# A change to a kernel

A Trainium2 kernel in Tile for eight cores. Each change is traced through the code before it is run; then its result is given, and at the end why.

## The inputs

From the reference program:

~~~python
D_MODEL = 1024
BATCH = 1
SEQ = 256
DEPTH = 2
CHUNK = 64
Q_BLOCK = 128
SSD_HEADS = 16
SSD_HEAD_DIM = 64
SSD_INNER = SSD_HEADS * SSD_HEAD_DIM
SSD_GROUPS = 2
SSD_STATE = 128
SSD_CONV = 4
SSD_CONV_DIM = SSD_INNER + 2 * SSD_GROUPS * SSD_STATE
SB_HEADS = 8
SB_HEAD_DIM = 64
SB_WIDTH = SB_HEADS * SB_HEAD_DIM
MLA_HEADS = 8
MLA_Q_RANK = 256
MLA_KV_RANK = 128
MLA_NOPE = 64
MLA_ROPE = 32
MLA_V = 64
ROPE_THETA = 10000.0
FOX_HEADS = 8
FOX_HEAD_DIM = 64
FOX_WIDTH = FOX_HEADS * FOX_HEAD_DIM
EVEN_IN = SSD_INNER + SSD_CONV_DIM + SSD_HEADS + 3 * SB_WIDTH
EVEN_OUT = SSD_INNER + SB_WIDTH
ODD_IN = MLA_Q_RANK + MLA_KV_RANK + MLA_ROPE + 3 * FOX_WIDTH + FOX_HEADS
ODD_OUT = MLA_HEADS * MLA_V + FOX_WIDTH
MOE_GROUPS = 4
MOE_EXPERTS_PER_GROUP = 4
MOE_EXPERTS = MOE_GROUPS * MOE_EXPERTS_PER_GROUP
MOE_TOP_K = 2
MOE_FF = 256
DEEPNORM_ALPHA = (2.0 * DEPTH) ** 0.25
DEEPNORM_BETA = (8.0 * DEPTH) ** -0.25
LN_EPS = 1e-5
RMS_EPS = 1e-6
N_EVEN = (DEPTH + 1) // 2
~~~

The reference program's inputs, by name, type and shape, before any split over the cores:

~~~text
x: bfloat16 [1, 256, 1024]
ev_w_in: bfloat16 [1, 1024, 4112]
ev_conv_w: bfloat16 [1, 4, 1536]
ev_conv_b: bfloat16 [1, 1536]
ev_dt_bias: bfloat16 [1, 16]
ev_a_log: bfloat16 [1, 16]
ev_d_skip: bfloat16 [1, 16]
ev_norm_g: bfloat16 [1, 1024]
ev_w_out: bfloat16 [1, 1536, 1024]
od_w_in: bfloat16 [1, 1024, 1960]
od_q_norm_g: bfloat16 [1, 256]
od_w_q_up: bfloat16 [1, 256, 768]
od_kv_norm_g: bfloat16 [1, 128]
od_w_kv_up: bfloat16 [1, 128, 1024]
od_f_bias: bfloat16 [1, 8]
od_w_out: bfloat16 [1, 1024, 1024]
ln1_g: bfloat16 [2, 1024]
ln1_b: bfloat16 [2, 1024]
ln2_g: bfloat16 [2, 1024]
ln2_b: bfloat16 [2, 1024]
moe_w_group: bfloat16 [2, 1024, 4]
moe_b_group: bfloat16 [2, 4]
moe_w_expert: bfloat16 [2, 1024, 16]
moe_b_expert: bfloat16 [2, 16]
moe_w_gate: bfloat16 [2, 16, 1024, 256]
moe_w_up: bfloat16 [2, 16, 1024, 256]
moe_w_down: bfloat16 [2, 16, 256, 1024]
~~~

## The kernel

This version passes the check below. Parts that the changes do not touch are left out, as marked.

~~~python
import math
import ml_dtypes
import numpy as np
from concourse import mybir, bass
AF = mybir.ActivationFunctionType
ALU = mybir.AluOpType
AX = mybir.AxisListType
BF = mybir.dt.bfloat16
F32 = mybir.dt.float32
RG = [list(range(8))]
NEG = -1.0e30
ALPHA = 4.0 ** 0.25
DBG = None
def input_shard_spec():
    c = ("core_a", "core_b", "hbm")
    return {
        "moe_w_gate": (None, c, None, None),
        "moe_w_up": (None, c, None, None),
        "moe_w_down": (None, c, None, None),
        "od_w_q_up": (None, None, c),
        "od_w_kv_up": (None, None, c),
    }
# ... lines 23 to 25 left out
        for ct, j in enumerate((r, 8 + r // 4, 10 + r // 4)):
# ... lines 27 to 38 left out
def kernel(tc, ins, outs):
    nc = tc.nc
    V, S, G, T = nc.vector, nc.scalar, nc.gpsimd, nc.tensor
    out = outs[0]
    sel_np, selg_np, rope_np = _consts()
    MSC = 1.0 / math.sqrt(96.0)
    d_sel, d_selg = nc.inline_tensor(sel_np, name="cst_s"), nc.inline_tensor(selg_np, name="cst_g")
    d_rope = nc.inline_tensor(rope_np, name="cst_r")
    ET = mybir.EngineType
    NOSYNC = mybir.DependencyInfo(mybir.DependencyClass.NoSync, mybir.DependencyReason.DATA)
    SYNC = mybir.DependencyInfo(mybir.DependencyClass.Sync, mybir.DependencyReason.DATA)
    def dep(a, b, info=NOSYNC):
        tc.add_manual_dep(a.ins, b.ins.name, info, reason="order")
    phase = {"pre": None, "acts": []}
    def act_set(name):
        p = S.preload_act_table_set(name)
        for a in phase["acts"]:
            dep(p, a)
        phase["pre"], phase["acts"] = p, []
    def A(o, i, func, **kw):
        r = S.activation(o, i, func, **kw)
        if phase["pre"] is not None:
            dep(r, phase["pre"])
        phase["acts"].append(r)
        return r
    opened = {}
    def mm(o, l, r, start, stop):
        q0, n = o.base_partition(), o.shape[0]
        quads = range(q0 // 32, (q0 + n + 31) // 32)
        have = opened.setdefault(o.name, {})
        first = [q for q in quads if q not in have]
        assert not first or len(first) == len(quads)
        i = T.matmul(o, lhsT=l, rhs=r, start=bool(first), stop=stop, skip_group_check=True)
        for q in quads:
            if first:
                have[q] = i
            else:
                dep(i, have[q])
        return i
    with tc.sbuf_pool(name="sb", bufs=1) as pool, tc.sbuf_pool(name="rot", bufs=2) as rot, tc.psum_pool(name="ps", bufs=7) as psp, tc.psum_pool(name="pw", bufs=1) as pwp, tc.manual_schedule(engines={ET.PE, ET.SP}):
        cnt = [0]
        def sb(shape, dt=BF, name=None):
            cnt[0] += 1
            return pool.tile(shape, dt, name=f"{name or 't'}_{cnt[0]}")
        def tmp(shape, dt, tag):
            cnt[0] += 1
            return rot.tile(shape, dt, name=f"{tag}_{cnt[0]}", tag=tag)
        def ps(shape=(128, 512), dt=F32):
            cnt[0] += 1
            return psp.tile(list(shape), dt, name=f"p_{cnt[0]}", tag="bank")
        wt = sb([128, 512], BF, "wt")
        V.memset(wt[:], 0.0)
        pwt = pwp.tile([128, 512], F32, name="pwt")
        def warm(n):
            for _ in range(n):
                T.matmul(pwt[:], lhsT=wt[:, 0:128], rhs=wt[:], start=True, stop=True, skip_group_check=True)
# ... lines 95 to 99 left out
        one_b = sb([128, 128], BF, "one_b")
        G.memset(one_b[:], 1.0)
        def mask(o, src, cmp, fill, sgn):
            G.affine_select(out=o, in_=src, pattern=[[sgn, 128]], compare_op=cmp, fill=fill, base=0, channel_multiplier=-sgn)
        cb = sb([128, 768], BF, "cb")
        ident, neg_strict, neg_causal, neg_causal_r = (cb[:, 128 * i_:128 * i_ + 128] for i_ in range(4))
        TRI = cb[:, 512:768]
# ... lines 107 to 113 left out
        NTRI = sb([128, 256], BF, "NTRI")
# ... lines 115 to 129 left out
        W = ins["ev_w_in"][0].rearrange("(k p) f -> p k f", p=128)
        wtm = sb([128, 8, 66], BF, "wtm")
        wcv = pool.tile([128, 3, 8, 128], BF, name="wcv", tag="win")
# ... lines 133 to 155 left out
        wo0y = pool.tile([128, 8, 1024], BF, name="wo0y", tag="wo")
# ... lines 157 to 159 left out
        mg, mu, md = [], [], []
        for l in range(2):
            mg.append(pool.tile([128, 2, 8, 256], BF, name=f"mg{l}", tag=f"mg{l}"))
            mu.append(pool.tile([128, 2, 8, 256], BF, name=f"mu{l}", tag=f"mu{l}"))
            md.append(pool.tile([128, 2, 2, 1024], BF, name=f"md{l}", tag=f"md{l}"))
        def load_wo0():
            wo = ins["ev_w_out"][0]
            nc.sync.dma_start(out=wo0s[:], in_=wo[1024:1536].rearrange("(k p) f -> p k f", p=64))
            load_wo0y(0)
        def load_wo0y(q):
            return nc.sync.dma_start(out=wo0y[:, 2 * q:2 * q + 2], in_=ins["ev_w_out"][0][256 * q:256 * q + 256].rearrange("(k p) f -> p k f", p=128))
        def load_router(l):
            r = [nc.sync.dma_start(out=wr[:, l, :, 0:4], in_=ins["moe_w_group"][l].rearrange("(k p) e -> p k e", p=128))]
            nc.sync.dma_start(out=wr[:, l, :, 4:20], in_=ins["moe_w_expert"][l].rearrange("(k p) e -> p k e", p=128))
            nc.sync.dma_start(out=br[:, l, 0:4], in_=ins["moe_b_group"][l:l + 1, :])
            nc.sync.dma_start(out=br[:, l, 4:20], in_=ins["moe_b_expert"][l:l + 1, :])
            return r
        def load_gu(l, es=(0, 1), part=0):
            r = []
            for e in es:
                if part in (0, 1):
                    r.append(nc.sync.dma_start(out=mg[l][:, e], in_=ins["moe_w_gate"][l, e].rearrange("(k p) f -> p k f", p=128)))
                if part in (0, 2):
                    r.append(nc.sync.dma_start(out=mu[l][:, e], in_=ins["moe_w_up"][l, e].rearrange("(k p) f -> p k f", p=128)))
            return r
        def load_md(l):
            r = []
            for e in range(2):
                r.append(nc.sync.dma_start(out=md[l][:, e], in_=ins["moe_w_down"][l, e].rearrange("(k p) f -> p k f", p=128)))
            return r
        v2 = sb([67, 128], BF, "v2")
        selg = sb([16, 2, 128], BF, "selg")
        def late_loads():
            r = []
            for n, nm in enumerate(("ln1_g", "ln1_b", "ln2_g", "ln2_b")):
                r.append(nc.sync.dma_start(out=v2[16 * n:16 * n + 16, :], in_=ins[nm][:, :].rearrange("l (k p) -> (l k) p", p=128)))
            r.append(nc.sync.dma_start(out=v2[64:66, :], in_=ins["od_q_norm_g"][0].rearrange("(k p) -> k p", p=128)))
            r.append(nc.sync.dma_start(out=v2[66:67, :], in_=ins["od_kv_norm_g"][0].rearrange("(k p) -> k p", p=128)))
            r.append(nc.sync.dma_start(out=selg[:], in_=d_selg[bass.ds(pid, 1)].rearrange("o e j m -> (o e) j m")))
            return r
# ... lines 200 to 209 left out
        def dbg(name, ap):
            if DBG == name:
                t = sb(list(ap.shape), BF, "dbg")
                V.tensor_copy(t[:], ap)
                n = 1
                for s_ in ap.shape[1:]:
                    n *= s_
                o = out.tensor if False else out[0]
                nc.sync.dma_start(out=o.flatten()[0:ap.shape[0] * n].rearrange("(p f) -> p f", f=n), in_=t[:])
                return True
        xT = sb([128, 8, 256], BF, "xT")
        for a in range(2):
            for h in range(2):
                p = ps([128, 4, 128], BF)
                for k in range(4):
                    T.transpose(p[:, k, :], xt[:, a, (4 * h + k) * 128:(4 * h + k + 1) * 128], ident)
                if h == 0:
                    V.tensor_copy(xT[:, 0:4, a * 128:a * 128 + 128], p[:])
                else:
                    A(xT[:, 4:8, a * 128:a * 128 + 128], p[:], AF.Copy)
            if a == 0:
                warm(1)
        if dbg("xT", xT[:].rearrange("p k t -> p (k t)")):
            return
        def bt(ap):
            return ap.unsqueeze(1).to_broadcast([128, 8, 32])
        def bt4(ap):
            return ap.unsqueeze(1).to_broadcast([128, 4, 32])
        def kk(tiles, k):
            return tiles[k // 4][:, k % 4, :]
        def bk(ap, n):
            return ap.unsqueeze(2).to_broadcast([128, n, 32])
        def v3(p, lo=0):
            return p[:, lo:lo + 256].rearrange("p (k t) -> p k t", t=32)
# ... lines 244 to 258 left out
        V.tensor_copy(hvf[:], pv[:, 16:20])
        def softplus_cols(xb, shape, name):
            m = sb(shape, F32, name + "m")
            V.tensor_scalar(m[:], xb, 40.0, None, op0=ALU.min)
            A(m[:], m[:], AF.Exp)
            l = sb(shape, F32, name + "l")
            A(l[:], m[:], AF.Ln, bias=1.0)
            o = sb(shape, F32, name + "o")
            V.tensor_tensor(o[:], l[:], xb, op=ALU.max)
            return o
        pcv = [ps() for _ in range(3)]
        pad = sb([128, 4, 259], BF, "pad")
        G.memset(pad[:, :, 0:3], 0.0)
        def proj(ct):
            for k in range(8):
                mm(pcv[ct][:, 0:256], wcv[:, ct, k], xT[:, k], k == 0, k == 7)
        def zlogits(p, last):
            mm(p[:, 0:256], k0[:, 0:128], q0[:], True, False)
            mm(p[:, 0:128], ident, neg_strict, False, last)
            mm(p[:, 256:384], k0[:, 128:256], q0[:, 128:256], True, False)
            mm(p[:, 256:384], ident, neg_strict, False, last)
        pz1 = ps()
        zlogits(pz1, True)
        warm(5)
        dtb = sb([128, 2, 2], F32, "dtb")
        V.tensor_tensor(dtb[:], pvv3[:, :, 64:66], hvf[:, 0:2].unsqueeze(1).to_broadcast([128, 2, 2]), op=ALU.add)
        ea = sb([128, 2], F32, "ea")
        A(ea[:], hvf[:, 2:4], AF.Exp)
        dt = softplus_cols(dtb[:], [128, 2, 2], "dt")
        da = sb([128, 2, 2], F32, "da")
        V.scalar_tensor_tensor(da[:], dt[:], -1.0, ea[:].unsqueeze(1).to_broadcast([128, 2, 2]), op0=ALU.mult, op1=ALU.mult)
        dah = sb([128, 2, 2, 2], BF, "dah")
        V.tensor_copy(dah[:, 0], da[:])
        V.tensor_tensor(dah[:, 1], da[:], dah[:, 0], op=ALU.subtract)
        zc = pool.tile([128, 384], F32, name="zc", tag="zc")
        V.tensor_scalar(zc[:], pz1[:, 0:384], 40.0, None, op0=ALU.min)
        A(zc[:], zc[:], AF.Exp)
        lz = pool.tile([128, 384], F32, name="lz", tag="lz")
        A(lz[:], zc[:], AF.Ln, bias=1.0)
        v0 = sb([128, 2, 64], BF, "v0")
        V.tensor_copy(v0[:], pvv3[:, :, 0:64])
        spz = sb([128, 384], F32, "spz")
        V.tensor_tensor(spz[:], lz[:], pz1[:, 0:384], op=ALU.max)
        sph_ = sb([128, 2, 384], BF, "sphl")
        A(sph_[:, 0], spz[:], AF.Copy)
        V.tensor_tensor(sph_[:, 1], spz[:], sph_[:, 0], op=ALU.subtract)
        pac = ps()
        for hl in range(2):
            mm(pac[:, 0:2], TRI[:, 0:128], dah[:, hl, 0, :], hl == 0, hl == 1)
        for hl in range(2):
            mm(pac[:, 2:4], TRI[:, 128:256], dah[:, hl, 0, :], False, False)
            mm(pac[:, 2:4], TRI[:, 0:128], dah[:, hl, 1, :], False, hl == 1)
        nac = sb([128, 2, 2], F32, "nac")
        V.tensor_scalar(nac[:].rearrange("p a h -> p (a h)"), pac[:, 0:4], -1.0, None, op0=ALU.mult)
        L = sb([128, 2, 384], BF, "L")
        pl = ps()
        for h in range(2):
            for hl in range(2):
                dab = [dah[:, hl, a, h:h + 1].to_broadcast([128, 128]) for a in range(2)]
                mm(pl[:, 256 * h:256 * h + 256], dab[0], TRI, h + hl == 0, False)
                mm(pl[:, 256 * h + 128:256 * h + 256], dab[1], TRI[:, 0:128], False, hl == 1)
        mm(pv[:, 0:16], v1[:], selt[:], False, True)
        mm(pv[0:64, 20:21], one_b[0:1, 0:64], rowv[:, 4:5], False, True)
        mm(pv[64:128, 20:21], one_b[0:1, 0:64], rowv[:, 5:6], False, True)
        cvc = sb([128, 21], F32, "cvc")
        V.tensor_copy(cvc[:, 0:16], pv[:, 0:16])
        V.tensor_copy(cvc[:, 20:21], pv[:, 20:21])
        diag = sb([128, 12, 128], BF, "diag")
        for k in range(4):
            G.tensor_scalar(diag[:, 4 + k, :], ident, cvc[:, 5 + k:6 + k], None, op0=ALU.mult)
            A(diag[:, 8 + k, :], ident, AF.Copy, scale=cvc[:, 10 + k:11 + k])
        proj(0)
        proj(1)
        pz2 = ps()
        zlogits(pz2, False)
        for hl in range(2):
            mm(pz2[:, 0:256], NTRI[:, 0:128], sph_[:, hl, 0:256], False, False)
            mm(pz2[:, 128:256], NTRI[:, 128:256], sph_[:, hl, 256:384], False, hl == 1)
            mm(pz2[:, 256:384], NTRI[:, 0:128], sph_[:, hl, 256:384], False, hl == 1)
        for h in range(2):
            seg = pool.tile([128, 384], F32, name=f"seg{h}", tag=("zc", "lz")[h])
            V.tensor_scalar(seg[:, 0:256], pl[:, 256 * h:256 * h + 256], nac[:, 0, h:h + 1], 0.0, op0=ALU.add, op1=ALU.min)
            V.tensor_scalar(seg[:, 256:384], pl[:, 256 * h + 128:256 * h + 256], nac[:, 1, h:h + 1], 0.0, op0=ALU.add, op1=ALU.min)
            A(L[:, h], seg[:], AF.Exp)
        wsb = sb([128, 384], BF, "wsb")
        A(wsb[:], pz2[:, 0:384], AF.Exp)
        proj(2)
        V.tensor_copy(pad[:, 2, 3:259], pcv[2][:, 0:256])
        xcv = sb([128, 256], F32, "xcv")
        V.tensor_scalar(xcv[:], pcv[0][:, 0:256], cvc[:, 3:4], None, op0=ALU.mult)
        for k in range(3):
            V.scalar_tensor_tensor(xcv[:, 3 - k:256], pcv[0][:, 0:253 + k], cvc[:, k:k + 1], xcv[:, 3 - k:256], op0=ALU.mult, op1=ALU.add)
        V.tensor_copy(pad[:, 1, 3:259], pcv[1][:, 0:256])
        psb = ps()
        psi = mm(psb[0:64, 0:256], v0[:, 0, :], wsb[:, 0:256], True, False)
        mm(psb[0:64, 128:256], v0[:, 1, :], wsb[:, 256:384], False, True)
        dep(load_wo0y(1), psi, SYNC)
        load_wo0y(2)
        load_wo0y(3)
        late_loads()
        sbo = sb([64, 256], BF, "sbo")
        V.tensor_copy(sbo[:], psb[0:64, 0:256])
        if dbg("sbo", sbo[:]):
            return
        def bcast(o, i, pat, kind, **kw):
            with tc.collective(replica_groups=RG, shared_outs=[o], sems=1) as cc:
                inc = cc.remote_dma_broadcast_einops(o, i, remote_sem=cc.sems[0], **{kind: pat}, **kw)
                cc.wait_inc(cc.sems[0], 16, acquire=[o])
        def bcasts(oi, pat, kind):
            with tc.collective(replica_groups=RG, shared_outs=[o for o, _ in oi], sems=len(oi)) as cc:
                for j, (o, i) in enumerate(oi):
                    cc.remote_dma_broadcast_einops(o, i, remote_sem=cc.sems[j], **{kind: pat})
                for j, (o, i) in enumerate(oi):
                    cc.wait_inc(cc.sems[j], 16, acquire=[o])
        sr = sb([64, 8, 32], BF, "sr")
        bcast(sr[:], sbo[:], "R p (S t) -> S p R t", "rearrange")
        act_set("silu_and_others")
        for ct in (1, 2):
            for k in range(4):
                mm(pcv[ct][:, 256:512], diag[:, ct * 4 + k, :], pad[:, ct, k:k + 256], k == 0, k == 3)
        xsT = sb([128, 256], BF, "xsT")
        o1 = A(xsT[:], xcv[:], AF.Silu, bias=cvc[:, 4:5])
        BT = sb([128, 256], BF, "BT")
        o2 = A(BT[:], pcv[1][:, 256:512], AF.Silu, bias=cvc[:, 9:10])
        dep(o2, o1)
        CT = sb([128, 256], BF, "CT")
        o3 = A(CT[:], pcv[2][:, 256:512], AF.Silu, bias=cvc[:, 14:15])
        dep(o3, o2)
        xsf = sb([128, 256], F32, "xsf")
        dep(A(xsf[:], xcv[:], AF.Silu, bias=cvc[:, 4:5]), o3)
        xsd = sb([128, 2, 128], BF, "xsd")
        pt = ps([128, 2, 128], BF)
# ... lines 391 to 407 left out
        def pos_half(h):
            for d in range(4 * h, 4 * h + 4):
                for r in range(8):
                    mm(pos[:, 32 * d:32 * d + 32], wo0s[:, r, d * 128:d * 128 + 128], sr[:, r, :], r == 0, r == 7)
        pos = ps()
        M = sb([128, 2, 384], BF, "M")
        py = ps()
# ... lines 415 to 417 left out
        for h in range(2):
            mm(py[64 * h:64 * h + 64, 0:256], xsd[:, 0, 64 * h:64 * h + 64], M[:, h, 0:256], True, False)
            mm(py[64 * h:64 * h + 64, 128:256], xsd[:, 1, 64 * h:64 * h + 64], M[:, h, 256:384], False, True)
        pos_half(0)
        pos_half(1)
        y2 = sb([128, 256], F32, "y2")
        V.scalar_tensor_tensor(y2[:], xsf[:], cvc[:, 20:21], py[:, 0:256], op0=ALU.mult, op1=ALU.add)
        yz = sb([128, 256], F32, "yz")
        yzi = V.tensor_tensor(yz[:], y2[:], sz[:], op=ALU.mult)
        if dbg("yz", yz[:]):
            return
        y3 = sb([128, 3, 256], BF, "y3")
        A(y3[:, 2], yz[:], AF.Square)
        V.tensor_scalar(y3[:, 0], yz[:], cvc[:, 15:16], None, op0=ALU.mult)
        V.scalar_tensor_tensor(y3[:, 1], yz[:], cvc[:, 15:16], y3[:, 0], op0=ALU.mult, op1=ALU.subtract)
        act_set("natural_log_exp_and_others")
        yr = sb([128, 3, 8, 32], BF, "yr")
        bcast(yr[:], y3[:], "R p c (S t) -> S p c R t", "rearrange")
        def layer_norm(pre, gcol, bcol, name, last=False):
            p = ps()
            for h in range(2):
                st = tmp([128, 4, 2, 32], BF, f"sq{h}")
                A(st[:, :, 1, :], pre[h][:], AF.Square)
                V.tensor_copy(st[:, :, 0, :], pre[h][:])
                for k in range(4):
                    mm(p[:, 0:64], o1024[:], st[:, k].rearrange("p c t -> p (c t)"), h + k == 0, h + k == 4)
            warm(3 if last else 5)
            m2 = tmp([128, 32], F32, "m2")
            A(m2[:], p[:, 0:32], AF.Square)
            var = tmp([128, 32], F32, "var")
            vi = V.tensor_tensor(var[:], p[:, 32:64], m2[:], op=ALU.subtract)
            A(var[:], var[:], AF.Ln, bias=eps[:, 0:1])
            rs = tmp([128, 32], F32, "rs")
            A(rs[:], var[:], AF.Exp, scale=-0.5)
            u, u3, xb, xf = ([tmp([128, 4, 32], dt_, f"{nm}{h}") for h in range(2)] for nm, dt_ in (("u", F32), ("u3", F32), ("xb", BF), ("xf", F32)))
            gv = [bk(vec[:, gcol + 4 * h:gcol + 4 * h + 4], 4) for h in range(2)]
            bv = [bk(vec[:, bcol + 4 * h:bcol + 4 * h + 4], 4) for h in range(2)]
            for h in (1, 0):
                dep(V.tensor_tensor(u[h][:], pre[h][:], bt4(p[:, 0:32]), op=ALU.subtract), vi)
            G.tensor_tensor(u[1][:], u[1][:], gv[1], op=ALU.mult)
            V.tensor_tensor(u[0][:], u[0][:], gv[0], op=ALU.mult)
            prev = None
            for o_, i_, w_, op_ in [(u3[h], u[h], bt4(rs[:]), ALU.mult) for h in range(2)] + [(xb[h], u3[h], bv[h], ALU.add) for h in range(2)]:
                cur = V.tensor_tensor(o_[:], i_[:], w_, op=op_)
                if prev is not None:
                    dep(cur, prev)
                prev = cur
            if last:
                return None, xb
            for h in range(2):
                V.tensor_tensor(xf[h][:], u3[h][:], bv[h], op=ALU.add)
            return xf, xb
        def lo_part(xf, xb):
            lo = [tmp([128, 4, 32], BF, f"lo{h}") for h in range(2)]
            for h in range(2):
                V.tensor_tensor(lo[h][:], xf[h][:], xb[h][:], op=ALU.subtract)
            return lo
        warm(3)
        t2 = sb([128, 8, 32], F32, "t2")
        V.scalar_tensor_tensor(t2[:], xo[:], ALPHA, v3(pos), op0=ALU.mult, op1=ALU.add)
        pss = ps()
        for r in range(8):
            arr = mm(pss[:, 0:32], o1024[:], yr[:, 2, r, :], r == 0, r == 7)
        rr = sb([128, 32], F32, "rr")
        A(rr[:], pss[:, 0:32], AF.Ln, bias=eps[:, 1:2])
        rrs = sb([128, 32], F32, "rrs")
        A(rrs[:], rr[:], AF.Exp, scale=-0.5)
        for i_ in load_gu(0, (0,)) + load_router(0) + load_gu(0, (1,), 1):
            dep(i_, arr, SYNC)
        poh = [ps(), ps()]
        def outp(h):
            for d in range(4):
                for r in range(8):
                    mm(poh[h][:, 64 * d:64 * d + 64], wo0y[:, r, (4 * h + d) * 128:(4 * h + d) * 128 + 128], yr[:, 0:2, r, :], r == 0, r == 7)
        outp(0)
        outp(1)
        pv2 = ps()
        mm(pv2[:, 0:67], v2[:], ident[0:67, 0:67], True, True)
        vec = sb([128, 67], F32, "vec")
        A(vec[:], pv2[:, 0:67], AF.Copy)
        warm(1)
        pre = []
        for h in range(2):
            po3 = poh[h][:, 0:256].rearrange("p (d c t) -> p d c t", d=4, c=2)
            t0, t1 = tmp([128, 4, 32], F32, "t0"), tmp([128, 4, 32], F32, "t1")
            pre.append(tmp([128, 4, 32], F32, f"pre{h}"))
            A(t0[:], po3[:, :, 1, :], AF.Copy)
            V.tensor_tensor(t1[:], po3[:, :, 0, :], t0[:], op=ALU.add)
            V.tensor_tensor(t1[:], t1[:], bt4(rrs[:]), op=ALU.mult)
            V.tensor_tensor(pre[h][:], t1[:], t2[:, 4 * h:4 * h + 4], op=ALU.add)
        xf, xb = layer_norm(pre, 0, 16, "l1")
        Wd = ins["od_w_in"][0].rearrange("(k p) f -> p k f", p=128)
        wsh = pool.tile([128, 8, 416], BF, name="wsh", tag="win")
        wfq = sb([128, 8, 128], BF, "wfq")
        wfv = sb([128, 8, 65], BF, "wfv")
        wqu = sb([128, 2, 128], BF, "wqu")
        wkv = sb([128, 128], BF, "wkv")
        fb = sb([1, 1], BF, "fb")
        rope = sb([128, 256], F32, "rope")
        ropo = sb([128, 32], F32, "ropo")
        def load_od():
            r = [nc.sync.dma_start(out=wsh[:], in_=Wd[:, :, 0:416])]
            r.append(nc.sync.dma_start(out=wfq[:, :, 0:64], in_=Wd[:, :, bass.ds(pid * 64 + 416, 64)]))
            nc.sync.dma_start(out=wfq[:, :, 64:128], in_=Wd[:, :, bass.ds(pid * 64 + 928, 64)])
            nc.sync.dma_start(out=wfv[:, :, 0:64], in_=Wd[:, :, bass.ds(pid * 64 + 1440, 64)])
            nc.sync.dma_start(out=wfv[:, :, 64:65], in_=Wd[:, :, bass.ds(pid * 1 + 1952, 1)])
            nc.sync.dma_start(out=wqu[:, :, 0:96], in_=ins["od_w_q_up"][0].rearrange("(k p) f -> p k f", p=128))
            nc.sync.dma_start(out=wkv[:], in_=ins["od_w_kv_up"][0])
            nc.sync.dma_start(out=fb[:], in_=ins["od_f_bias"][0:1, bass.ds(pid, 1)])
            nc.sync.dma_start(out=rope[64:128, :], in_=d_rope[:, :])
            nc.sync.dma_start(out=ropo[64:128, :], in_=d_rope[:, bass.ds(pid * 32, 32)])
            return r
        wo1b = []
        def load_wo1(h):
            if not wo1b:
                wo1b.append(pool.tile([128, 8, 1024], BF, name="wo1", tag="wo"))
            wo = ins["od_w_out"][0]
            a, c = h // 2, h % 2
            return [nc.sync.dma_start(out=wo1b[0][64 * a:64 * a + 64, 4 * c:4 * c + 4], in_=wo[512 * a + 256 * c:512 * a + 256 * c + 256].rearrange("(k p) f -> p k f", p=64))]
        def moe(l, xf, xb):
            xr = [tmp([128, 8, 4, 32], BF, f"xr{h}") for h in range(2)]
            bcasts([(xr[h][:], xb[h][:]) for h in range(2)], "R p k t -> S p R k t", "repeat")
            lo = lo_part(xf, xb)
            pl = ps()
            mm(pl[0:32, 0:20], one_b[0:1, 0:32], br[:, l, :], True, False)
            for k in range(8):
                mm(pl[0:32, 0:20], kk(xb, k), wr[:, l, k, :], False, False)
            warm(2)
            for k in range(8):
                rlast = mm(pl[0:32, 0:20], kk(lo, k), wr[:, l, k, :], False, k == 7)
            if l == 0:
                for i_ in load_gu(0, (1,), 2):
                    dep(i_, rlast, SYNC)
            lg = pl
            sc = tmp([32, 16], F32, "sc")
            V.tensor_reduce(sc[:, 0:1], lg[0:32, 0:4], axis=AX.X, op=ALU.max)
            V.tensor_scalar(sc[:, 1:2], sc[:, 0:1], -1.0, None, op0=ALU.mult)
            ge = tmp([32, 4], F32, "ge")
            A(ge[:], lg[0:32, 0:4], AF.Exp, bias=sc[:, 1:2], accum_out=sc[:, 2:3])
            pen = tmp([32, 4], F32, "pen")
            V.tensor_scalar(pen[:], lg[0:32, 0:4], sc[:, 0:1], NEG, op0=ALU.is_lt, op1=ALU.mult)
            el = tmp([32, 4, 4], F32, "el")
            V.tensor_tensor(el[:], lg[0:32, 4:20].rearrange("p (g e) -> p g e", e=4), pen[:].unsqueeze(2).to_broadcast([32, 4, 4]), op=ALU.add)
            elf = el[:].rearrange("p g e -> p (g e)")
            V.max(sc[:, 8:16], elf)
            V.tensor_scalar(sc[:, 3:4], sc[:, 8:9], -1.0, None, op0=ALU.mult)
            ee = tmp([32, 16], F32, "ee")
# ... lines 565 to 575 left out
            for e in range(2):
                for f in range(2):
# ... lines 578 to 590 left out
                    elif e == 0:
                        pgb = ps()
                        for j in range(2):
                            mm(pgb[:, 256 * j:256 * j + 256], selg[:, j, :], gr[:].rearrange("e r t -> e (r t)"), True, True)
                        A(gb[:].rearrange("p j t -> p (j t)"), pgb[:], AF.Copy)
                    sg = tmp([128, 256], BF, f"sg{e}")
                    first = A(sg[:], p[:, 0:256], AF.Silu)
                    if e + f == 0:
                        for i_ in load_md(l) + (load_od() if l == 0 else []):
                            dep(i_, first, SYNC)
                        held = (p, sg)
                        continue
                    for ff, (p_, sg_) in ((0, held), (1, (p, sg))) if e + f == 1 and e == 0 else ((f, (p, sg)),):
                        s2 = tmp([128, 256], BF, "s2")
                        V.tensor_tensor(s2[:], p_[:, 256:512], gb[:, e, :], op=ALU.mult)
                        V.tensor_tensor(hid[:, 2 * e + ff, :], sg_[:], s2[:], op=ALU.mult)
            yss, yys = [], []
            for hq in range(2):
                pp = [ps(), ps()]
                for kf in ((0, 1, 2), (3,)):
                    for q in range(2):
                        for d2 in range(2):
                            d = hq * 4 + q * 2 + d2
                            for f in kf:
                                mm(pp[q][:, 256 * d2:256 * d2 + 256], md[l][:, f // 2, f % 2, d * 128:d * 128 + 128], hid[:, f, :], f == 0, f == 3)
                for q in range(2):
                    qq = 2 * hq + q
                    ys = pool.tile([128, 8, 2, 32], BF, name=f"ys{l}{qq}", tag=f"ys{qq}")
                    yy = pool.tile([128, 8, 2, 32], BF, name=f"yy{l}{qq}", tag=f"yy{qq}")
                    dst = ys[:].rearrange("p s d t -> p d s t")
                    src = pp[q][:].rearrange("p (d s t) -> p d s t", d=2, t=32)
                    if q == 0:
                        V.tensor_copy(dst, src)
                    else:
                        A(dst, src, AF.Copy)
                    yss.append(ys)
                    yys.append(yy)
            bcasts([(yys[q][:], yss[q][:]) for q in range(4)], "R p S d t -> S p R d t", "rearrange")
            act_set("natural_log_exp_and_others")
            pre = []
            for h in range(2):
                pm = ps()
                warm(h)
                for q in range(2):
                    for r in range(8):
                        mm(pm[:, 64 * q:64 * q + 64], ident, yys[2 * h + q][:, r].rearrange("p d t -> p (d t)"), r == 0, r == 7)
                pre.append(tmp([128, 4, 32], F32, f"pre{h}"))
                yin = V.scalar_tensor_tensor(pre[h][:], xf[h][:], ALPHA, pm[:, 0:128].rearrange("p (k t) -> p k t", t=32), op0=ALU.mult, op1=ALU.add)
            warm(1)
            if l == 0:
                for i_ in load_wo1(0):
                    dep(i_, yin, SYNC)
            return layer_norm(pre, 32 + 8 * l, 48 + 8 * l, f"l2{l}", last=l == 1)
        xf, xb = moe(0, xf, xb)
# ... lines 645 to 652 left out
        bcasts([(xrs[h][:], xb[h][:]) for h in range(2)], "R p k t -> S p k R t", "repeat")
        def xrk(k):
            return xrs[k // 4][:, k % 4]
        xlo = lo_part(xf, xb)
        pc = ps()
        pkp = ps()
        for xp in (xb, xlo):
            for c in range(3):
                for k in range(8):
                    gate3 = mm(pc[:, 32 * c:32 * c + 32], wsh[:, k, c * 128:c * 128 + 128], kk(xp, k), False, xp is xlo and k == 7)
                    if xp is xb and c + k == 0:
                        for i_ in load_wo1(1):
                            dep(i_, gate3, SYNC)
        for xp in (xb, xlo):
            for k in range(8):
                mm(pkp[:, 0:32], wkp[:, k, :], kk(xp, k), False, xp is xlo and k == 7)
        sqc = sb([128, 96], BF, "sqc")
        A(sqc[:], pc[:, 0:96], AF.Square)
        ka = sb([128, 32], F32, "ka")
        V.tensor_tensor(ka[64:128], pkp[64:128, 0:32], ropo[64:128], op=ALU.mult)
        pcg = sb([128, 3, 32], F32, "pcg")
        for c in range(3):
            V.tensor_scalar(pcg[:, c, :], pc[:, 32 * c:32 * c + 32], vec[:, 64 + c:65 + c], None, op0=ALU.mult)
        pst = ps()
        for c in range(2):
            mm(pst[:, 32 * c:32 * c + 32], o256[:], sqc[:, 0:32], c == 0, False)
            mm(pst[:, 32 * c:32 * c + 32], o256[:], sqc[:, 32:64], False, True)
        mm(pst[:, 64:96], o128[:], sqc[:, 64:96], True, True)
        warm(2)
        rl = sb([128, 96], F32, "rl")
        A(rl[:], pst[:, 0:96], AF.Ln, bias=eps[:, 1:2])
        rq = sb([128, 96], F32, "rq")
        A(rq[:], rl[:], AF.Exp, scale=-0.5)
        mm(pst[64:128, 128:160], sel2[64:128, :], ka[64:128, :], False, True)
        cn = sb([128, 4, 32], F32, "cn")
        G.memset(cn[:, 3, :], 0.0)
        V.tensor_copy(cn[64:128, 3, :], pst[64:128, 128:160])
        V.tensor_tensor(cn[:, 0:3], pcg[:], rq[:].rearrange("p (c t) -> p c t", t=32), op=ALU.mult)
        cs = [sb([128, 4, 32], BF, "cs") for _ in range(2)]
        V.tensor_copy(cs[0][:], cn[:])
        V.tensor_tensor(cs[1][:], cn[:], cs[0][:], op=ALU.subtract)
        cr = [sb([128, 4, 8, 32], BF, "cr") for _ in range(2)]
        bcasts([(cr[h][:], cs[h][:]) for h in range(2)], "R p c t -> S p c R t", "repeat")
        def crv(h, c):
            return cr[h][:, c].rearrange("p r t -> p (r t)")
        pfm = ps()
        for a in range(2):
            for k in range(8):
                mm(pfm[:, 65 * a:65 * a + 65], xrk(k)[:, 4 * a:4 * a + 4, :].rearrange("p r t -> p (r t)"), wfv[:, k, :], k == 0, k == 7)
            mm(pfm[:, 65 * a + 64:65 * a + 65], one_b[0:1, :], fb[:], False, True)
        pfq = ps()
        for k in range(8):
            mm(pfq[:, 0:256], wfq[:, k], xrk(k).rearrange("p r t -> p (r t)"), k == 0, k == 7)
        fx = sb([128, 2, 1], F32, "fx")
        fm3 = pfm[:, 0:130].rearrange("p (a d) -> p a d", d=65)
        V.tensor_scalar(fx[:], fm3[:, :, 64:65], -1.0, None, op0=ALU.mult)
        sp = softplus_cols(fx[:], [128, 2, 1], "fsp")
        sph = sb([128, 2, 2, 1], BF, "sph")
        V.tensor_copy(sph[:, 0], sp[:])
        V.tensor_tensor(sph[:, 1], sp[:], sph[:, 0], op=ALU.subtract)
        fq = sb([64, 256], BF, "fq")
        V.tensor_scalar(fq[:], pfq[0:64, 0:256], 0.125, None, op0=ALU.mult)
        fk = sb([64, 256], BF, "fk")
        A(fk[:], pfq[64:128, 0:256], AF.Copy)
        fv = sb([128, 2, 64], BF, "fv")
        V.tensor_copy(fv[:], fm3[:, :, 0:64])
        pat = ps()
        def attention(q, k, v, negr, half, fcum=None):
            pr = ps()
            mm(pr[:, 0:128], q[:, 0:128], k[:, 0:128], True, False)
            mm(pr[:, 128:384], q[:, 128:256], k[:], True, False)
            if fcum is not None:
                for hl in range(2):
                    spb = [fcum[:, hl, a, 0:1].to_broadcast([128, 128]) for a in range(2)]
                    mm(pr[:, 0:128], spb[0], TRI[:, 0:128], False, False)
                    mm(pr[:, 128:384], spb[0], TRI, False, False)
                    mm(pr[:, 256:384], spb[1], TRI[:, 0:128], False, False)
            mm(pr[:, 0:128], ident, negr, False, True)
            mm(pr[:, 256:384], ident, negr, False, True)
            mx = tmp([128, 2], F32, "mx")
            V.tensor_reduce(mx[:, 1:2], pr[:, 128:384], axis=AX.X, op=ALU.max)
            V.tensor_reduce(mx[:, 0:1], pr[:, 0:128], axis=AX.X, op=ALU.max)
            nm = tmp([128, 2], F32, "nm")
            V.tensor_scalar(nm[:], mx[:], -1.0, None, op0=ALU.mult)
            yield
            e = tmp([128, 384], BF, "e")
            sm = tmp([128, 2], F32, "sm")
            A(e[:, 128:384], pr[:, 128:384], AF.Exp, bias=nm[:, 1:2], accum_out=sm[:, 1:2])
            A(e[:, 0:128], pr[:, 0:128], AF.Exp, bias=nm[:, 0:1], accum_out=sm[:, 0:1])
            rc = tmp([128, 2], F32, "rc")
            V.reciprocal(rc[:], sm[:])
            en = tmp([128, 384], BF, "en")
            V.tensor_scalar(en[:, 128:384], e[:, 128:384], rc[:, 1:2], None, op0=ALU.mult)
            V.tensor_scalar(en[:, 0:128], e[:, 0:128], rc[:, 0:1], None, op0=ALU.mult)
            yield
            pt_ = ps([128, 384], BF)
            for b_ in range(3):
                T.transpose(pt_[:, 128 * b_:128 * b_ + 128], en[:, 128 * b_:128 * b_ + 128], ident)
            et = tmp([128, 384], BF, "et")
            V.tensor_copy(et[:], pt_[:])
            o = pat[64 * half:64 * half + 64]
            mm(o[:, 0:256], v[:, 0, :], et[:, 0:256], True, False)
            mm(o[:, 128:256], v[:, 1, :], et[:, 256:384], False, True)
            yield
        fox = attention(fq, fk, fv, neg_causal_r, 1, sph)
        next(fox)
        pk = ps()
        for h in range(2):
            gate4 = mm(pk[0:64, 0:256], wkv[:, 0:64], crv(h, 2), h == 0, h == 1)
        for i_ in load_wo1(2) + load_wo1(3) + load_router(1) + load_gu(1, (0,), 1):
            dep(i_, gate4, SYNC)
        pq = ps()
        for c in range(2):
            for h in range(2):
                mm(pq[:, 0:256], wqu[:, c, :], crv(h, c), False, c + h == 2)
        pv_ = ps()
        for a in range(2):
            mm(pv_[:, 64 * a:64 * a + 64], crv(0, 2)[:, 128 * a:128 * a + 128], wkv[:, 64:128], True, True)
        mq = sb([128, 256], F32, "mq")
        mk = sb([128, 256], F32, "mk")
        A(mk[0:64], pk[0:64, 0:256], AF.Copy)
        V.tensor_tensor(mk[64:128], crv(0, 3)[64:128], crv(1, 3)[64:128], op=ALU.add)
        V.scalar_tensor_tensor(mq[64:128], pq[64:128, 0:256], MSC, rope[64:128, :], op0=ALU.mult, op1=ALU.mult)
        V.tensor_scalar(mq[0:64], pq[0:64, 0:256], MSC, None, op0=ALU.mult)
        mv = sb([128, 2, 64], BF, "mv")
        warm(3)
        mla = attention(mq, mk, mv, neg_chunk_r, 0)
        next(mla)
        A(mv[:].rearrange("p a d -> p (a d)"), pv_[:, 0:128], AF.Copy)
        next(fox)
        next(fox)
        next(mla)
        warm(3)
        next(mla)
        warm(3)
        ao = sb([128, 256], BF, "ao")
        V.tensor_copy(ao[:], pat[:, 0:256])
# ... lines 790 to 794 left out
        pre = []
# ... lines 796 to 805 left out
        xf, xb = layer_norm(pre, 8, 24, "l3")
        xf, xb = moe(1, xf, xb)
# ... lines 808 to 817 left out
        orr = [pool.tile([32, 8, 256], BF, name=f"orr{q}", tag=("wo", "mg0", "mu0", "md0")[q]) for q in range(4)]
# ... lines 819 to 822 left out
~~~

## The check

Each version is built for the chip and then run in the instruction-level simulator with its race detector on. The run must end, and the outputs must be finite and agree with the reference within bounds. A version can fail by a data race, a semaphore race, a deadlock, NaN or inf, wrong values, a read of memory that it has not written, or a refusal by the build. The simulator fills memory that was never written with NaN and refuses most reads of bytes that still belong to an earlier tile. Tile gives a tile its slot at its first write; tiles of one tag take their slots in the order in which the code first writes them, while other ready work may be reordered; a deadlock over slots is found when the kernel is built.

## Change 1, to the kernel above

~~~diff
--- before.py
+++ after.py
@@ -227,8 +227,6 @@
                     V.tensor_copy(xT[:, 0:4, a * 128:a * 128 + 128], p[:])
                 else:
                     A(xT[:, 4:8, a * 128:a * 128 + 128], p[:], AF.Copy)
-            if a == 0:
-                warm(1)
         if dbg("xT", xT[:].rearrange("p k t -> p (k t)")):
             return
         def bt(ap):
@@ -279,7 +277,7 @@
             mm(p[:, 256:384], ident, neg_strict, False, last)
         pz1 = ps()
         zlogits(pz1, True)
-        warm(5)
+        proj(0)
         dtb = sb([128, 2, 2], F32, "dtb")
         V.tensor_tensor(dtb[:], pvv3[:, :, 64:66], hvf[:, 0:2].unsqueeze(1).to_broadcast([128, 2, 2]), op=ALU.add)
         ea = sb([128, 2], F32, "ea")
@@ -301,7 +299,7 @@
         V.tensor_tensor(spz[:], lz[:], pz1[:, 0:384], op=ALU.max)
         sph_ = sb([128, 2, 384], BF, "sphl")
         A(sph_[:, 0], spz[:], AF.Copy)
-        V.tensor_tensor(sph_[:, 1], spz[:], sph_[:, 0], op=ALU.subtract)
+        sphlo = V.tensor_tensor(sph_[:, 1], spz[:], sph_[:, 0], op=ALU.subtract)
         pac = ps()
         for hl in range(2):
             mm(pac[:, 0:2], TRI[:, 0:128], dah[:, hl, 0, :], hl == 0, hl == 1)
@@ -327,7 +325,6 @@
         for k in range(4):
             G.tensor_scalar(diag[:, 4 + k, :], ident, cvc[:, 5 + k:6 + k], None, op0=ALU.mult)
             A(diag[:, 8 + k, :], ident, AF.Copy, scale=cvc[:, 10 + k:11 + k])
-        proj(0)
         proj(1)
         pz2 = ps()
         zlogits(pz2, False)
@@ -337,7 +334,8 @@
             mm(pz2[:, 256:384], NTRI[:, 0:128], sph_[:, hl, 256:384], False, hl == 1)
         for h in range(2):
             seg = pool.tile([128, 384], F32, name=f"seg{h}", tag=("zc", "lz")[h])
-            V.tensor_scalar(seg[:, 0:256], pl[:, 256 * h:256 * h + 256], nac[:, 0, h:h + 1], 0.0, op0=ALU.add, op1=ALU.min)
+            sgi = V.tensor_scalar(seg[:, 0:256], pl[:, 256 * h:256 * h + 256], nac[:, 0, h:h + 1], 0.0, op0=ALU.add, op1=ALU.min)
+            dep(sgi, sphlo)
             V.tensor_scalar(seg[:, 256:384], pl[:, 256 * h + 128:256 * h + 256], nac[:, 1, h:h + 1], 0.0, op0=ALU.add, op1=ALU.min)
             A(L[:, h], seg[:], AF.Exp)
         wsb = sb([128, 384], BF, "wsb")
@@ -353,9 +351,6 @@
         psi = mm(psb[0:64, 0:256], v0[:, 0, :], wsb[:, 0:256], True, False)
         mm(psb[0:64, 128:256], v0[:, 1, :], wsb[:, 256:384], False, True)
         dep(load_wo0y(1), psi, SYNC)
-        load_wo0y(2)
-        load_wo0y(3)
-        late_loads()
         sbo = sb([64, 256], BF, "sbo")
         V.tensor_copy(sbo[:], psb[0:64, 0:256])
         if dbg("sbo", sbo[:]):
@@ -375,7 +370,10 @@
         act_set("silu_and_others")
         for ct in (1, 2):
             for k in range(4):
-                mm(pcv[ct][:, 256:512], diag[:, ct * 4 + k, :], pad[:, ct, k:k + 256], k == 0, k == 3)
+                cvi = mm(pcv[ct][:, 256:512], diag[:, ct * 4 + k, :], pad[:, ct, k:k + 256], k == 0, k == 3)
+        dep(load_wo0y(2), cvi, SYNC)
+        load_wo0y(3)
+        late_loads()
         xsT = sb([128, 256], BF, "xsT")
         o1 = A(xsT[:], xcv[:], AF.Silu, bias=cvc[:, 4:5])
         BT = sb([128, 256], BF, "BT")
@@ -433,15 +431,17 @@
         act_set("natural_log_exp_and_others")
         yr = sb([128, 3, 8, 32], BF, "yr")
         bcast(yr[:], y3[:], "R p c (S t) -> S p c R t", "rearrange")
-        def layer_norm(pre, gcol, bcol, name, last=False):
+        def layer_norm(pre, gcol, bcol, name, last=False, after=None, nw=5):
             p = ps()
             for h in range(2):
                 st = tmp([128, 4, 2, 32], BF, f"sq{h}")
-                A(st[:, :, 1, :], pre[h][:], AF.Square)
+                sqi = A(st[:, :, 1, :], pre[h][:], AF.Square)
+                if after is not None:
+                    dep(sqi, after)
                 V.tensor_copy(st[:, :, 0, :], pre[h][:])
                 for k in range(4):
                     mm(p[:, 0:64], o1024[:], st[:, k].rearrange("p c t -> p (c t)"), h + k == 0, h + k == 4)
-            warm(3 if last else 5)
+            warm(3 if last else nw)
             m2 = tmp([128, 32], F32, "m2")
             A(m2[:], p[:, 0:32], AF.Square)
             var = tmp([128, 32], F32, "var")
@@ -486,9 +486,10 @@
             dep(i_, arr, SYNC)
         poh = [ps(), ps()]
         def outp(h):
-            for d in range(4):
-                for r in range(8):
-                    mm(poh[h][:, 64 * d:64 * d + 64], wo0y[:, r, (4 * h + d) * 128:(4 * h + d) * 128 + 128], yr[:, 0:2, r, :], r == 0, r == 7)
+            for rs_ in (range(6), range(6, 8)):
+                for d in range(4):
+                    for r in rs_:
+                        mm(poh[h][:, 64 * d:64 * d + 64], wo0y[:, r, (4 * h + d) * 128:(4 * h + d) * 128 + 128], yr[:, 0:2, r, :], r == 0, r == 7)
         outp(0)
         outp(1)
         pv2 = ps()
@@ -501,11 +502,11 @@
             po3 = poh[h][:, 0:256].rearrange("p (d c t) -> p d c t", d=4, c=2)
             t0, t1 = tmp([128, 4, 32], F32, "t0"), tmp([128, 4, 32], F32, "t1")
             pre.append(tmp([128, 4, 32], F32, f"pre{h}"))
-            A(t0[:], po3[:, :, 1, :], AF.Copy)
+            t0i = A(t0[:], po3[:, :, 1, :], AF.Copy)
             V.tensor_tensor(t1[:], po3[:, :, 0, :], t0[:], op=ALU.add)
             V.tensor_tensor(t1[:], t1[:], bt4(rrs[:]), op=ALU.mult)
             V.tensor_tensor(pre[h][:], t1[:], t2[:, 4 * h:4 * h + 4], op=ALU.add)
-        xf, xb = layer_norm(pre, 0, 16, "l1")
+        xf, xb = layer_norm(pre, 0, 16, "l1", after=t0i, nw=7)
         Wd = ins["od_w_in"][0].rearrange("(k p) f -> p k f", p=128)
         wsh = pool.tile([128, 8, 416], BF, name="wsh", tag="win")
         wfq = sb([128, 8, 128], BF, "wfq")
@@ -546,7 +547,7 @@
             for k in range(8):
                 rlast = mm(pl[0:32, 0:20], kk(lo, k), wr[:, l, k, :], False, k == 7)
             if l == 0:
-                for i_ in load_gu(0, (1,), 2):
+                for i_ in load_gu(0, (1,), 2) + load_md(0):
                     dep(i_, rlast, SYNC)
             lg = pl
             sc = tmp([32, 16], F32, "sc")
@@ -596,7 +597,7 @@
                     sg = tmp([128, 256], BF, f"sg{e}")
                     first = A(sg[:], p[:, 0:256], AF.Silu)
                     if e + f == 0:
-                        for i_ in load_md(l) + (load_od() if l == 0 else []):
+                        for i_ in load_od() if l == 0 else load_md(l):
                             dep(i_, first, SYNC)
                         held = (p, sg)
                         continue
@@ -606,23 +607,33 @@
                         V.tensor_tensor(hid[:, 2 * e + ff, :], sg_[:], s2[:], op=ALU.mult)
             yss, yys = [], []
             for hq in range(2):
-                pp = [ps(), ps()]
+                nb = 2 * hq + 2
+                pp = [ps() for _ in range(nb)]
+                def dst_(i):
+                    return pp[i // 2][:, 256 * (i % 2):256 * (i % 2) + 256] if hq == 0 else pp[i][:, 0:256]
                 for kf in ((0, 1, 2), (3,)):
-                    for q in range(2):
-                        for d2 in range(2):
-                            d = hq * 4 + q * 2 + d2
-                            for f in kf:
-                                mm(pp[q][:, 256 * d2:256 * d2 + 256], md[l][:, f // 2, f % 2, d * 128:d * 128 + 128], hid[:, f, :], f == 0, f == 3)
+                    for i in range(4):
+                        d = hq * 4 + i
+                        for f in kf:
+                            mm(dst_(i), md[l][:, f // 2, f % 2, d * 128:d * 128 + 128], hid[:, f, :], f == 0, f == 3)
                 for q in range(2):
                     qq = 2 * hq + q
                     ys = pool.tile([128, 8, 2, 32], BF, name=f"ys{l}{qq}", tag=f"ys{qq}")
                     yy = pool.tile([128, 8, 2, 32], BF, name=f"yy{l}{qq}", tag=f"yy{qq}")
-                    dst = ys[:].rearrange("p s d t -> p d s t")
-                    src = pp[q][:].rearrange("p (d s t) -> p d s t", d=2, t=32)
-                    if q == 0:
-                        V.tensor_copy(dst, src)
+                    if hq == 0:
+                        dst = ys[:].rearrange("p s d t -> p d s t")
+                        src = pp[q][:].rearrange("p (d s t) -> p d s t", d=2, t=32)
+                        if q == 0:
+                            V.tensor_copy(dst, src)
+                        else:
+                            A(dst, src, AF.Copy)
                     else:
-                        A(dst, src, AF.Copy)
+                        for d2 in range(2):
+                            src = pp[2 * q + d2][:, 0:256].rearrange("p (s t) -> p s t", t=32)
+                            if d2 == 0:
+                                V.tensor_copy(ys[:, :, d2, :], src)
+                            else:
+                                A(ys[:, :, d2, :], src, AF.Copy)
                     yss.append(ys)
                     yys.append(yy)
             bcasts([(yys[q][:], yss[q][:]) for q in range(4)], "R p S d t -> S p R d t", "rearrange")
@@ -678,12 +689,21 @@
             mm(pst[:, 32 * c:32 * c + 32], o256[:], sqc[:, 0:32], c == 0, False)
             mm(pst[:, 32 * c:32 * c + 32], o256[:], sqc[:, 32:64], False, True)
         mm(pst[:, 64:96], o128[:], sqc[:, 64:96], True, True)
-        warm(2)
+        pfm = ps()
+        def fm_half(a):
+            for k in range(8):
+                mm(pfm[:, 65 * a:65 * a + 65], xrk(k)[:, 4 * a:4 * a + 4, :].rearrange("p r t -> p (r t)"), wfv[:, k, :], k == 0, k == 7)
+            mm(pfm[:, 65 * a + 64:65 * a + 65], one_b[0:1, :], fb[:], False, True)
+        fm_half(0)
         rl = sb([128, 96], F32, "rl")
         A(rl[:], pst[:, 0:96], AF.Ln, bias=eps[:, 1:2])
         rq = sb([128, 96], F32, "rq")
         A(rq[:], rl[:], AF.Exp, scale=-0.5)
         mm(pst[64:128, 128:160], sel2[64:128, :], ka[64:128, :], False, True)
+        fm_half(1)
+        pfq = ps()
+        for k in range(8):
+            mm(pfq[:, 0:256], wfq[:, k], xrk(k).rearrange("p r t -> p (r t)"), k == 0, k == 7)
         cn = sb([128, 4, 32], F32, "cn")
         G.memset(cn[:, 3, :], 0.0)
         V.tensor_copy(cn[64:128, 3, :], pst[64:128, 128:160])
@@ -695,14 +715,6 @@
         bcasts([(cr[h][:], cs[h][:]) for h in range(2)], "R p c t -> S p c R t", "repeat")
         def crv(h, c):
             return cr[h][:, c].rearrange("p r t -> p (r t)")
-        pfm = ps()
-        for a in range(2):
-            for k in range(8):
-                mm(pfm[:, 65 * a:65 * a + 65], xrk(k)[:, 4 * a:4 * a + 4, :].rearrange("p r t -> p (r t)"), wfv[:, k, :], k == 0, k == 7)
-            mm(pfm[:, 65 * a + 64:65 * a + 65], one_b[0:1, :], fb[:], False, True)
-        pfq = ps()
-        for k in range(8):
-            mm(pfq[:, 0:256], wfq[:, k], xrk(k).rearrange("p r t -> p (r t)"), k == 0, k == 7)
         fx = sb([128, 2, 1], F32, "fx")
         fm3 = pfm[:, 0:130].rearrange("p (a d) -> p a d", d=65)
         V.tensor_scalar(fx[:], fm3[:, :, 64:65], -1.0, None, op0=ALU.mult)
@@ -711,9 +723,9 @@
         V.tensor_copy(sph[:, 0], sp[:])
         V.tensor_tensor(sph[:, 1], sp[:], sph[:, 0], op=ALU.subtract)
         fq = sb([64, 256], BF, "fq")
-        V.tensor_scalar(fq[:], pfq[0:64, 0:256], 0.125, None, op0=ALU.mult)
+        fqi = V.tensor_scalar(fq[:], pfq[0:64, 0:256], 0.125, None, op0=ALU.mult)
         fk = sb([64, 256], BF, "fk")
-        A(fk[:], pfq[64:128, 0:256], AF.Copy)
+        dep(fqi, A(fk[:], pfq[64:128, 0:256], AF.Copy))
         fv = sb([128, 2, 64], BF, "fv")
         V.tensor_copy(fv[:], fm3[:, :, 0:64])
         pat = ps()
@@ -730,15 +742,16 @@
             mm(pr[:, 0:128], ident, negr, False, True)
             mm(pr[:, 256:384], ident, negr, False, True)
             mx = tmp([128, 2], F32, "mx")
-            V.tensor_reduce(mx[:, 1:2], pr[:, 128:384], axis=AX.X, op=ALU.max)
-            V.tensor_reduce(mx[:, 0:1], pr[:, 0:128], axis=AX.X, op=ALU.max)
-            nm = tmp([128, 2], F32, "nm")
-            V.tensor_scalar(nm[:], mx[:], -1.0, None, op0=ALU.mult)
+            V.tensor_reduce(mx[:, 1:2], pr[:, 128:384], axis=AX.X, op=ALU.max, negate=True)
+            V.tensor_reduce(mx[:, 0:1], pr[:, 0:128], axis=AX.X, op=ALU.max, negate=True)
             yield
             e = tmp([128, 384], BF, "e")
             sm = tmp([128, 2], F32, "sm")
-            A(e[:, 128:384], pr[:, 128:384], AF.Exp, bias=nm[:, 1:2], accum_out=sm[:, 1:2])
-            A(e[:, 0:128], pr[:, 0:128], AF.Exp, bias=nm[:, 0:1], accum_out=sm[:, 0:1])
+            ei = A(e[:, 128:384], pr[:, 128:384], AF.Exp, bias=mx[:, 1:2], accum_out=sm[:, 1:2])
+            A(e[:, 0:128], pr[:, 0:128], AF.Exp, bias=mx[:, 0:1], accum_out=sm[:, 0:1])
+            if fcum is not None:
+                dep(ei, mki)
+                dep(ei, mqi)
             rc = tmp([128, 2], F32, "rc")
             V.reciprocal(rc[:], sm[:])
             en = tmp([128, 384], BF, "en")
@@ -770,12 +783,12 @@
             mm(pv_[:, 64 * a:64 * a + 64], crv(0, 2)[:, 128 * a:128 * a + 128], wkv[:, 64:128], True, True)
         mq = sb([128, 256], F32, "mq")
         mk = sb([128, 256], F32, "mk")
-        A(mk[0:64], pk[0:64, 0:256], AF.Copy)
-        V.tensor_tensor(mk[64:128], crv(0, 3)[64:128], crv(1, 3)[64:128], op=ALU.add)
+        mki = A(mk[0:64], pk[0:64, 0:256], AF.Copy)
+        G.tensor_tensor(mk[64:128], crv(0, 3)[64:128], crv(1, 3)[64:128], op=ALU.add)
         V.scalar_tensor_tensor(mq[64:128], pq[64:128, 0:256], MSC, rope[64:128, :], op0=ALU.mult, op1=ALU.mult)
-        V.tensor_scalar(mq[0:64], pq[0:64, 0:256], MSC, None, op0=ALU.mult)
+        mqi = A(mq[0:64], pq[0:64, 0:256], AF.Copy, scale=MSC)
         mv = sb([128, 2, 64], BF, "mv")
-        warm(3)
+        warm(1)
         mla = attention(mq, mk, mv, neg_chunk_r, 0)
         next(mla)
         A(mv[:].rearrange("p a d -> p (a d)"), pv_[:, 0:128], AF.Copy)
~~~

### Trace

1. Hunks in diff order.
- The `warm(1)` after the first `xT` half goes.
- `warm(5)` becomes `proj(0)`, which moves up (bank `pcv[0]`).
- `sphlo` is named, and `dep(sgi, sphlo)` is added (tags `zc`, `lz`).
- `load_wo0y(2)`, `load_wo0y(3)` and `late_loads()` move behind the conv matmuls.
- `layer_norm` gains `after` and `nw`.
- `outp` splits `r` into 0..5 and 6..7.
- `load_md(0)` moves to the router.
- The down projection uses 2 banks, then 4.
- `pfm` and `pfq` move above the `cr` collective.
- `dep(fqi, A(fk...))` is added.
- `negate=True` replaces `nm`, and `ei` gets two deps.
- `mk[64:128]` moves to GpSimd, `mq[0:64]` to ScalarE, and `warm(3)` becomes `warm(1)`.

2. Removed warms. `pwt` has its own pool and no printed line reads it; `wt` is memset. Nothing depends on the count.

3. `proj(0)` early. It reads `wcv[:, 0, k]` and `xT[:, k]`; all of `xT` is copied before `pz1`. `pcv[0]` now holds a slot until the `xcv` operations, which need `cvc`, hence `pv`, after `pac` and `pl`. Can PE block on a slot before those matmuls? Printed live tiles at `pl` are `pv`, the `pvv3` bank, `pz1`, `pcv[0]`, `pac` and `pl`, six of seven. `pz1` is freed by `spz`, `pac` by `nac`, and the `pvv3` bank by `v0` and `dtb`, none needing a later PE instruction. Lines 244 to 258 are left out, so a further holder is unseen. For `pz2`, `pz1`'s release needs only earlier work. No printed cycle.

4. `dep(sgi, sphlo)`. Both are VectorE, and `sphlo` is emitted first. It needs `spz` and `sph_[:, 0]`. `seg0` needs `zc` freed by the `Ln`, and `seg1` needs `lz` freed by `spz`. The edge points backward in the code, so it closes.

5. Moved loads. `dep(load_wo0y(2), cvi, SYNC)` waits for the conv matmul with ct=2, k=3, which needs `pad`, `diag` and `pcv[2]`. Those do not come from the moved loads. Readers are `outp` (`wo0y` r=4..7), `pv2` (`v2`) and `pgb` (`selg`), all later in code. SP keeps code order, with its wait on a PE instruction that precedes all readers. Closed.

6. `layer_norm`. `after=t0i` is the h=1 copy, since the loop rebinds `t0i`. `Square` of `pre[0]` then follows it on ScalarE. `t0i` needs `poh[1]`, produced by `outp(1)` before any `layer_norm` matmul. The other printed calls leave `after=None`. `nw` only counts warms.

7. `outp`. For h=0: d=0 gets r=0..5, then d=1..3, then r=6,7 for each. `mm` ignores its `start` argument and opens a bank's quadrants once, by `opened`. The Trainium skill states that `first_mm` clears the whole bank's bits and that a matmul without it overwrites where the bit is clear and adds where it is set. So d=0,r=0 clears; d=1,r=0 overwrites columns 64..127; d=0,r=6 adds. All 32 terms land.

8. `load_md`. `for i_ in load_od() if l == 0 else load_md(l)` parses as one conditional iterable. At l=0, `md[0]` is loaded after `rlast`, before `hid` is used; at l=1, `load_md(1)` is still issued. Each is loaded once.

9. Down projection. hq=0 gives `dst_(0..3)` = bank 0 columns 0 and 256, then bank 1 likewise. hq=1 gives four separate banks, columns 0:256. `dst_` is called in the iteration that binds `pp` and `hq`. For i=3, d=7, the read is `pp[2*1+1]`, placed in `ys[:, :, 1, :]`, shape [128, 8, 32] on both sides. That equals the old mapping. Slots: the four hq=1 banks stay open, and the two hq=0 banks are freed by copies needing only earlier PE work. The gate banks are partly left out; the printed reads through `s2` and `sg` precede `hid`. Six of seven suffices even without early release.

10. `pfm`, `pfq` early. `xrk` and its collective precede them, `wfv`, `wfq` and `fb` come from `load_od`, and every core sends `xrs` before its PE can wait on it. Live banks are `pc`, `pkp`, `pst`, `pfm`, `pfq`, five. `pat` is written later, and the fox `pr` makes six; `pk` then makes seven, and `pc`, `pkp` and `pst` are each read out before `cr`. The second `pfm` half overwrites bits left clear, then adds. The interleaved `pst[64:128, 128:160]` is a different bank.

11. `dep(fqi, A(fk[:], pfq[64:128, 0:256], AF.Copy))`. Here the dependent instruction is traced before its prerequisite. Does a cycle arise? `fqi` reads partitions 0..63 of `pfq` and writes `fq`; the `fk` copy reads 64..127 and writes `fk`. There is no RAW, WAR or WAW between them, and the quadrants differ, which the Trainium skill says may be accessed together. If Tile added an order for any two engines in one bank, in trace order, `fk` after `fqi` would meet `fqi` after `fk` and the build would find a cycle. Whether two reads in disjoint quadrants get such an edge is not settled by printed lines. On data dependences alone the edge is acyclic: `fk` needs only `pfq` and the active table. This remains the main risk.

12. Attention. `negate=True` makes `mx` the negated maximum, then the `Exp` bias; both columns are written before use, and `nm` has no remaining reader. `mki` and `mqi` are closure names: the first `next(fox)` stops at the first yield, and both are assigned before the second `next(fox)` emits `ei`. `mla` has `fcum=None`. `mki` needs `pk` and `mqi` needs `pq`; neither needs `ei`. PE reaches them with `pat`, fox `pr`, `pk`, `pq`, `pv_` held, and `mla`'s `pr` is a sixth. No cycle.

13. Engine legality. The GpSimd `mk` add reads SBUF `cr` views and writes SBUF `mk`, with no PSUM operand. `mqi` copies PSUM to SBUF with `scale=MSC`, the same factor as before. `mq[64:128]` and `mk[0:64]` keep their writers, so all 128 partitions are written before `mla`.

14. Weighing. Index maps, bank openings, load destinations and slot counts agree with the earlier results. The riskiest new line is step 11's backward-pointing edge; it closes if disjoint reads carry no trace-order edge, as their separate partitions and outputs suggest. Second is slot pressure around the left-out lines. The forecast is a pass, with a build-time cycle the main alternative.

Verdict before the run: it passes the check (chance of passing: 64 in 100).

### Result

The version deadlocked.

~~~text
concourse.bass_interp.DeadlockException: Deadlock detected!
Core 0, ins I-1189, InstTensorScalarPtr from kernel.py::726 deadlocked waiting for instruction I-1191, InstActivation from kernel.py::59 to start in instruction I-1189
Core 0, ins I-1191, InstActivation from kernel.py::59 deadlocked waiting for instruction I-1189, InstTensorScalarPtr from kernel.py::726 to complete in instruction I-1191
Core 0, ins I-1196, InstMatmult from kernel.py::71 deadlocked waiting for instruction I-1189, InstTensorScalarPtr from kernel.py::726 to complete in instruction I-1196
Core 0, ins I-1196, InstMatmult from kernel.py::71 deadlocked waiting for instruction I-1191, InstActivation from kernel.py::59 to complete in instruction I-1196
Core 0, ins I-1197, InstMatmult from kernel.py::71 deadlocked waiting for instruction I-1189, InstTensorScalarPtr from kernel.py::726 to complete in instruction I-1197
Core 0, ins I-1197, InstMatmult from kernel.py::71 deadlocked waiting for instruction I-1191, InstActivation from kernel.py::59 to complete in instruction I-1197
Core 0, ins I-1197, InstMatmult from kernel.py::71 deadlocked waiting for instruction I-1196, InstMatmult from kernel.py::71 to start in instruction I-1197
Core 0, ins I-1198, InstMatmult from kernel.py::71 deadlocked waiting for instruction I-1197, InstMatmult from kernel.py::71 to start in instruction I-1198
Core 0, ins I-1199, InstMatmult from kernel.py::71 deadlocked waiting for instructi
~~~

## Trying a fix

Step 11 found this cycle. Line 726 is `fqi`, I-1189, which awaits the start of I-1191, the `fk` copy; that awaits I-1189's completion through Tile's same-bank order on `pfq`. Tracing `fk` first supplies agreeing orders. No other printed `dep` points backward. The message is cut.

~~~diff
--- before.py
+++ after.py
@@ -724,7 +724,7 @@
         V.tensor_tensor(sph[:, 1], sp[:], sph[:, 0], op=ALU.subtract)
         fq = sb([64, 256], BF, "fq")
-        fqi = V.tensor_scalar(fq[:], pfq[0:64, 0:256], 0.125, None, op0=ALU.mult)
         fk = sb([64, 256], BF, "fk")
-        dep(fqi, A(fk[:], pfq[64:128, 0:256], AF.Copy))
+        fki = A(fk[:], pfq[64:128, 0:256], AF.Copy)
+        dep(V.tensor_scalar(fq[:], pfq[0:64, 0:256], 0.125, None, op0=ALU.mult), fki)
         fv = sb([128, 2, 64], BF, "fv")
         V.tensor_copy(fv[:], fm3[:, :, 0:64])
~~~

The copy into `fk` is traced first, so the bank order on `pfq` and the manual edge both run from `fk` to `fq`. Both need only `pfq`, and the fox matmuls then have both operands. No tile, slot or load is added. The remaining risk is what the deadlock hid: `negate=True`, the GpSimd add into `mk`, and the edges from `mki` and `mqi` to `ei`, all of which read as sound. Chance of passing: 88 in 100.

The patched version passed the check.

The pass confirms that tracing the `fk` copy before the `fq` scaling closes the cycle, and that nothing it hid fails the check; the patched version was not run on a chip. The patch cures the fault and keeps the change's order, `fk` first. The kept `dep` only repeats the bank order. Nothing of the change is given up. The other hunks passed together, none of them tested alone.

## Why change 1 failed

The rule that decides the case is the builder's: two engines' accesses to one bank of a PSUM tile are serialized in the order of the code, here also the two reads of disjoint partitions of `pfq`. The message bears it out, since the copy waits for the scaling with no data dependence between them. The Trainium skill's PSUM page, which lets different quadrants of a bank be accessed together, describes the hardware and does not loosen this order. Before the change the same two reads stood without `dep`, so only one edge joined them.

On a chip. The build stops while the instructions are being ordered, so no program exists and nothing reaches a chip.

The trace in hindsight. Step 11 met the fault and did not settle it. It named the possible cycle, then rested on "On data dependences alone the edge is acyclic", and set the hardware's permission for different quadrants beside a question that is about the builder's rule. Step 14 then took disjoint reads to get no edge, "as their separate partitions and outputs suggest", and forecast a pass. The printed code shows one tile `pfq`, two engines, and `dep` pointing from the later-written instruction to the earlier; with bank-wide ordering in code order that is a certain cycle.

Step 12's slot count is also loose: it holds `pat` while `pq` and `mla`'s `pr` are taken, but `pat` is first written at fox's third `next`, after them. Counting it there is harmless. The slot pressure that step 14 listed second did not show: the patched version passed with the same PSUM tiles. Steps 4, 5 and 10, and step 12 apart from that count, hold.

To carry over. When a manual edge is added between two engines' accesses to one PSUM tile, check that it points in the order in which the code writes them. The builder orders same-bank accesses that way, in `pfq` even two reads of disjoint partitions, so a manual edge alone cannot reverse the order; here the instructions were swapped in the code.
